# A change to a kernel

A Trainium2 kernel in raw Bass. Each change is traced through the code before it is run; then its result is given, and at the end why.

## The inputs

From the reference program:

~~~python
D_MODEL = 1024
BATCH = 1
SEQ = 256
DEPTH = 2
N_MIXERS = 2
N_A_LAYERS = (DEPTH + 1) // 2
N_B_LAYERS = DEPTH // 2
NORM_EPS = 1e-6
A_WIDTH = 2 * D_MODEL
A_GROUPS = 8
A_CHUNK = 128
A_GROUP_DIM = A_WIDTH // A_GROUPS
B_HEADS = 4
B_KEY_DIM = D_MODEL // 2
B_VAL_DIM = D_MODEL
B_HEAD_K = B_KEY_DIM // B_HEADS
B_HEAD_V = B_VAL_DIM // B_HEADS
B_GATE_RANK = 16
B_GATE_NORM = 16.0
B_CHUNK = 64
B_PROJ = 2 * B_KEY_DIM + 2 * B_VAL_DIM + B_GATE_RANK
P_HEADS = 8
P_NKEYS = 128
P_EXPERTS = P_NKEYS * P_NKEYS
P_QDIM = 256
P_HALF = P_QDIM // 2
P_TOPK = 16
P_BLOCK = 128
kernel_name = "hybrid_gmlp_gla_peer_trunk"
_drawn_inputs = setup_inputs
def setup_inputs(seed: int = 0) -> dict:
    key = jax.random.key(seed)
    ks = jax.random.split(key, 24)
    f32 = jnp.float32
    def nrm(k, shape, scale):
        return jax.random.normal(k, shape, f32) * scale
    return {
        "x": nrm(ks[0], (BATCH, SEQ, D_MODEL), 1.0),
        "norm_mix": 1.0 + nrm(ks[1], (DEPTH, D_MODEL), 0.02),
        "norm_ffn": 1.0 + nrm(ks[2], (DEPTH, D_MODEL), 0.02),
        "final_norm": 1.0 + nrm(ks[3], (D_MODEL,), 0.02),
        "a_w_in": nrm(ks[4], (N_A_LAYERS, D_MODEL, 2 * A_WIDTH), D_MODEL ** -0.5),
        "a_b_in": nrm(ks[5], (N_A_LAYERS, 2 * A_WIDTH), 0.02),
        "a_ln_g": 1.0 + nrm(ks[6], (N_A_LAYERS, A_WIDTH), 0.02),
        "a_ln_b": nrm(ks[7], (N_A_LAYERS, A_WIDTH), 0.02),
        "a_w_s": nrm(ks[8], (N_A_LAYERS, A_GROUPS, A_CHUNK, A_CHUNK), A_CHUNK ** -0.5),
        "a_b_s": 1.0 + nrm(ks[9], (N_A_LAYERS, A_GROUPS, A_CHUNK), 0.02),
        "a_w_out": nrm(ks[10], (N_A_LAYERS, A_WIDTH, D_MODEL), A_WIDTH ** -0.5),
        "b_w_in": nrm(ks[11], (N_B_LAYERS, D_MODEL, B_PROJ), D_MODEL ** -0.5),
        "b_w_g2": nrm(ks[12], (N_B_LAYERS, B_GATE_RANK, B_KEY_DIM), B_GATE_RANK ** -0.5),
        "b_b_g": nrm(ks[13], (N_B_LAYERS, B_KEY_DIM), 0.02),
        "b_norm": 1.0 + nrm(ks[14], (N_B_LAYERS, B_HEAD_V), 0.02),
        "b_w_out": nrm(ks[15], (N_B_LAYERS, B_VAL_DIM, D_MODEL), B_VAL_DIM ** -0.5),
        "p_w_q": nrm(ks[16], (DEPTH, D_MODEL, P_HEADS * P_QDIM), D_MODEL ** -0.5),
        "p_k1": nrm(ks[17], (DEPTH, P_NKEYS, P_HALF), P_HALF ** -0.5),
        "p_k2": nrm(ks[18], (DEPTH, P_NKEYS, P_HALF), P_HALF ** -0.5),
        "p_u": nrm(ks[19], (DEPTH, P_EXPERTS, D_MODEL), D_MODEL ** -0.5),
        "p_v": nrm(ks[20], (DEPTH, P_EXPERTS, D_MODEL), P_HEADS ** -0.5),
    }
def setup_inputs(seed=0):
    import zlib
    import numpy as np
    out = dict(_drawn_inputs(seed))
    spreads = {}
    factors = {'final_norm': 2.986, 'b_b_g': 6.669, 'b_norm': 3.887}
    for name, (base, spread) in spreads.items():
        noise = np.random.default_rng([zlib.crc32(name.encode()), seed]).standard_normal(out[name].shape)
        drawn = base * np.exp(spread * noise) if base else spread * noise
        out[name] = __import__('jax').numpy.asarray(drawn.astype(out[name].dtype))
    for name, factor in factors.items():
        out[name] = (out[name] * factor).astype(out[name].dtype)
    return out
~~~

## The kernel

This version passes the check below. Parts that the changes do not touch are left out, as marked.

~~~python
from contextlib import ExitStack
import numpy as np
import concourse.bass as bass
from concourse import mybir
F32 = mybir.dt.float32
F32R = mybir.dt.float32r
BF16 = mybir.dt.bfloat16
U32 = mybir.dt.uint32
U8 = mybir.dt.uint8
ALU = mybir.AluOpType
ACT = mybir.ActivationFunctionType
AX = mybir.AxisListType
P = 128
# ... lines 14 to 25 left out
B_HEADS = 4
B_HK = 128
B_HV = 256
B_KEY = B_HEADS * B_HK
B_RANK = 16
B_LEVELS = 7
# ... lines 32 to 105 left out
FIRST_LEVEL, LEVEL_ROWS = 28, 4
# ... lines 107 to 114 left out
def level_number(h, L):
    return (L + 1 if h == 1 or L == 0 else L) + (B_LEVELS + 1) * h
def level_bank(h, L):
    return 2 + (level_number(h, L) - (B_LEVELS + 1) * h - 1) % 2
# ... lines 119 to 141 left out
def trunk(nc, t, out):
    with ExitStack() as ctx:
# ... lines 144 to 200 left out
        (_, gq, gk, gcum, ed0, ed1, qe0, ke0, qe1, ke1, k_last, score_in, score_x, bv) = overlay([
            ("pad_rows", [P, ROW_SLOTS * 2 * D], F32),
            ("gq", [P, B_HEADS, P], F32),
            ("gk", [P, B_HEADS, P], F32),
            ("gcum", [P, B_HEADS, P], F32),
            ("ed0", [P, B_HEADS, P], F32),
            ("ed1", [P, B_HEADS, P], F32),
            ("qe0", [P, B_HEADS, P], F32),
            ("ke0", [P, B_HEADS, P], F32),
            ("qe1", [P, B_HEADS, P], F32),
            ("ke1", [P, B_HEADS, P], F32),
            ("k_last", [P, B_HEADS, P], F32),
            ("score_in", [P, B_HEADS, P], F32),
            ("score_x", [P, B_HEADS, P], F32),
            ("bv", [P, TT, D], F32),
        ])
        (_, br, bo) = overlay([
            ("pad_decays", [P, ROW_SLOTS * 2 * D + 5 * B_HEADS * P], F32),
# ... lines 219 to 221 left out
        ed, qe, ke = [ed0, ed1], [qe0, qe1], [ke0, ke1]
# ... lines 223 to 233 left out
        masks = sb("masks", [P, B_LEVELS + 1, P], U8)
# ... lines 235 to 240 left out
        head_ms = sb("head_ms", [P, 4, B_HEADS])
# ... lines 242 to 254 left out
        psum = ctx.enter_context(nc.psum_tensor("psum", [P, 8, BANK], F32))
# ... lines 256 to 300 left out
        gcum_done, gcum_copied, qk_copied = sem("gcum_done"), sem("gcum_copied"), sem("qk_copied")
        score_zeroed, diff_ready, decay_ready, qk_decayed, level_done, level_kept = (
            sem("score_zeroed"), sem("diff_ready"), sem("decay_ready"), sem("qk_decayed"), sem("level_done"), sem("level_kept"))
# ... lines 304 to 326 left out
        def _(sp):
            def load(src, slot):
                sp.dma_start(raw[slot][:, :], src).then_inc(raw_loaded[slot], 16)
            def stage(name, first, start, end):
                count = first + start - RAW_SLOTS + 1
# ... lines 332 to 369 left out
            for m, (name, c, h) in enumerate(WEIGHTS):
# ... lines 371 to 383 left out
                if m == PLACE["b_rv", N_BRV - 1, 1]:
                    sp.wait_ge(qk_decayed, 2 * (B_LEVELS + 1))
# ... lines 386 to 396 left out
        def _(pool):
# ... lines 398 to 452 left out
            for n in range(2 * ROWS):
# ... lines 454 to 457 left out
                if n == MASKS_AT:
                    pool.wait_ge(query_used, len(QUERIES))
                    pool.dma_start(masks[:, :, :], t["masks"]).then_inc(gla_loaded, 16)
                    pool.wait_ge(scores_done[0], len(QUERIES) // 2)
                    pool.dma_start(w_g2, t["w_g2"]).then_inc(gla_loaded, 16)
                    pool.memset(score_in[:, :, :], 0.0).then_inc(score_zeroed, 1)
                if n == 2 * PICKS + 2 * TOPK:
                    pool.wait_ge(o_done, 1)
                    pool.memset(score_in[:, :, :], 0.0).then_inc(score_zeroed, 1)
# ... lines 467 to 471 left out
        def _(act):
# ... lines 473 to 490 left out
            def turned(dst, ready, copied, first, bank):
                for half in range(2):
                    act.wait_ge(ready, first + half + 1)
                    act.activation(dst[:, 4 * half:4 * half + 4, :], psum[:, bank + half, :].rearrange("p (a b) -> p a b", a=4),
                                   ACT.Copy).then_inc(copied, 1)
            def spread_x(first, h):
                act.wait_ge(x_turned, 2 * h + first // 4 + 1)
                for kb in range(first, first + 4):
# ... lines 499 to 582 left out
                    if j == 7:
                        act.wait_ge(shared_used, c % 2 + 1)
                    elif ("w_q1", c) in HELD:
                        act.wait_ge(held_used, HELD_USES.index((c, h)) + 1)
                    else:
                        act.wait_ge(weight_used, PLACE["w_q1", c, h] + 1)
                    if j >= 2:
                        act.wait_ge(scores_done[1], j - 1)
                    act.activation(qT[:, 2 * (j % 2) + c % 2, 0:P], psum[:, query_bank(j) + c % 2, 0:P], ACT.Copy).then_inc(q_copied[1], 1)
            def head_scores(h, g):
                j = query_number(h, g)
                act.wait_ge(scores_done[1], j + 1)
                if h == 1:
                    act.wait_ge(shifted, 2 * P_HEADS + g + 1)
                act.activation(scores[:, 0, 2 * g:2 * g + 2, :].rearrange("p a b -> p (a b)"), psum[:, score_bank(j), 0:T],
                               ACT.Copy).then_inc(scores_copied[1], 1)
            def exp(j):
                _, h, g, _ = group_of(j * TOPK)
                act.wait_ge(shifted, j + 1)
                act.activation(gate[:, h, g, :], gate[:, h, g, :], ACT.Exp).then_inc(exps, 1)
                act.preload_act_table(ACT.Gelu)
            gelus = [0]
            def gelu(n, many):
                _, h, g, k = group_of(n)
                act.wait_ge(dotted, n + many)
                act.activation(acted[:, n // TOPK % 2, k:k + many], dots[:, n // TOPK % 2, k:k + many], ACT.Gelu).then_inc(gelu_done, 1)
                gelus[0] += 1
            def spread_gate(n):
                _, h, g, k = group_of(n)
                m = product_rows(n)
                act.wait_ge(gates_ready, n // TOPK + 1)
                if m >= 2 * BATCH:
                    act.wait_ge(diag_ready, m - 2 * BATCH + 1)
                act.activation(gate_diag[:, m % (2 * BATCH), :], ident, ACT.Copy, scale=gate[:, h, g, k:k + 1]).then_inc(gate_spread, 1)
            def weigh(n):
                _, h, g, k = group_of(n)
                m = product_rows(n)
                act.wait_ge(gate_spread, m + 1)
                act.wait_ge(gelu_done, gelus[0])
                if m >= DIAGS:
                    act.wait_ge(row_used, m - DIAGS + 1)
                act.activation(diag[:, m % DIAGS, :], gate_diag[:, m % (2 * BATCH), :], ACT.Copy, scale=acted[:, n // TOPK % 2, k:k + 1]).then_inc(diag_ready, 1)
            def copy_gain(number, bank):
                for d in range(2):
                    act.wait_ge(gain_spread, 2 * number + d + 1)
                    act.activation(gain_row[:, d * BANK:(d + 1) * BANK], psum[:, bank + d, :], ACT.Copy, scale=16.0).then_inc(gain_copied, 1)
            def mix(h, w):
                base = 4 + 2 * h
                if w == SUMS:
                    square(2, h)
                if w == ROOT:
                    root(2, h)
                if w == TURNED:
                    act.wait_ge(gla_loaded, 16 * N_GLA)
                    for half in range(2):
                        act.wait_ge(hn_turned[2], 2 * h + half + 1)
                        for c in range(4):
                            kb = 4 * half + c
                            ins = act.activation(hT_mix[:, kb, :], psum[:, base + half, c * P:(c + 1) * P], ACT.Copy, scale=gain_cols[:, 1, kb:kb + 1])
                        ins.then_inc(hT_mix_ready, 1)
                if w == LOW_RANK + 2:
                    act.wait_ge(ones_made, 1)
                    act.wait_ge(glr_done, h + 1)
                    act.activation(g_lrT[0:B_RANK, :], psum[0:B_RANK, base, 0:P], ACT.Copy).then_inc(glr_copied, 1)
                c = (w - FIRST_QK - 2) // 2
                if (w - FIRST_QK) % 2 == 0 and 0 <= c < N_BQK:
                    act.wait_ge(weight_used, PLACE["b_qk", c, h] + 1)
                    src = psum[:, c % 4, c // 4 * P:(c // 4 + 1) * P]
                    if c < B_HEADS:
                        act.activation(gq[:, c, :], src, ACT.Copy, scale=float(B_HK) ** -0.5).then_inc(qk_copied, 1)
                    else:
                        act.activation(gk[:, c - B_HEADS, :], src, ACT.Copy).then_inc(qk_copied, 1)
                if w == DECAY_Z:
                    act.wait_ge(la_done, h + 1)
                    act.activation(z_tmp, psum[:, base + 1, :], ACT.Abs).then_inc(la_abs, 1)
                if w == DECAY_Z + 1:
                    act.wait_ge(la_abs, h + 1)
                    act.activation(z_tmp, z_tmp, ACT.Exp, scale=-1.0).then_inc(la_exp, 1)
                    act.wait_ge(la_exp, h + 1)
                    act.activation(z_tmp, z_tmp, ACT.Ln, bias=1.0).then_inc(la_ln, 1)
# ... lines 663 to 677 stand in the diff
                        act.activation(bv[:, h, half * BANK:(half + 1) * BANK], psum[:, base + half, :], ACT.Copy).then_inc(bv_copied, 1)
                if w == SIGMOID:
                    act.wait_ge(weight_used, PLACE["b_rv", KB - 1, h] + 1)
                    act.wait_ge(level_done, level_number(h, B_LEVELS))
                    for half in range(2):
                        act.activation(bo[:, half * BANK:(half + 1) * BANK], psum[:, half, :], ACT.Sigmoid).then_inc(sig_done, 1)
                if w == OUT + 2:
                    act.wait_ge(silu_done, h + 1)
                    act.wait_ge(o_done, h + 1)
                    for d in range(B_HEADS):
                        ins = act.activation(bo[:, d * B_HV:(d + 1) * B_HV], psum[:, d // 2, (d % 2) * B_HV:(d % 2 + 1) * B_HV],
                                             ACT.Square, accum_out=head_ms[:, 0, d:d + 1])
                    ins.then_inc(o_squares, 1)
                if w == OUT + 5:
                    act.wait_ge(o_ms, h + 1)
                    act.activation(head_ms[:, 2, :], head_ms[:, 1, :], ACT.Sqrt).then_inc(o_rms, 1)
                if w == O_TURN + 2:
                    turned(hT_mix, o_turned, oT_ready, 2 * h, 2)
                if w == X_SUMS:
                    square(3, h)
                if w == X_ROOT:
                    root(3, h)
                if w == X_TURN + 2:
                    turned(hT_query, hn_turned[3], hT_query_ready, 2 * h, 2)
            def queries(at, place):
                for h, g, first in place:
                    if at == first + 3:
                        head_queries(h, g)
                    if at == first + 6:
                        head_scores(h, g)
            copy_query(1)
            copy_scores(0)
            act.preload_act_table(ACT.Exp)
            exp(0)
            copy_y(1, 1)
            for n in range(BATCH):
                if not is_added(n):
                    spread_gate(n)
            for n in range(0, 2 * ROWS, BATCH):
                gelu(n, BATCH)
                for c in range(BATCH):
                    if n + BATCH + c < 2 * ROWS and not is_added(n + BATCH + c):
                        spread_gate(n + BATCH + c)
                for c in range(BATCH):
                    if not is_added(n + c):
                        weigh(n + c)
                    at, w = n + c, (n + c) % PICKS
                    if at == 1:
                        copy_query(3)
                    if at == 3:
                        copy_scores(1)
                    if at - QUERY_COPY in QUERY_AT:
                        copy_query(QUERY_AT.index(at - QUERY_COPY))
                    if at - SCORE_COPY in QUERY_AT[1::2]:
                        copy_scores(QUERY_AT.index(at - SCORE_COPY) // 2)
                    if at == SUM_ADD:
                        square(1, 1)
                    if at == SUM_ROOT:
                        root(1, 1)
                    if at - 2 in GAIN_ROWS:
                        copy_gain(*GAIN_ROWS[at - 2])
                    queries(at, HEAD_PLACES)
                    if PICKS <= at < 3 * PICKS:
                        mix(at // PICKS - 1, w)
                    if at >= 3 * PICKS and w == SUMS:
                        square(4, 0)
                    if at >= 3 * PICKS and w == ROOT:
                        root(4, 0)
                done = n + BATCH
                j = done // TOPK + 1
                if done % TOPK == (TOPK // 2 if j != 1 else TOPK - 4) and j < GROUPS:
                    exp(j)
            act.preload_act_table(ACT.Sqrt)
            square(4, 1)
            root(4, 1)
        @block.vector
        def _(dve):
            def lo_at(n):
                dve.wait_ge(hi_ready, n + 1)
                s = split_slot(n)
# ... lines 758 to 774 left out
            def scale(i, h, load):
# ... lines 776 to 781 left out
                for half in range(2):
                    cols = slice(half * BANK, (half + 1) * BANK)
                    dve.scalar_tensor_tensor(hn[:, h, cols], x[:, h, cols], rstd[:, h:h + 1], gain_row[:, cols],
                                             ALU.mult, ALU.mult).then_inc(hn_ready[i], 1)
            def x_lo(first, h):
                dve.wait_ge(hT_hi_ready, x_number(first + 3, h))
                for kb in range(first, first + 4):
                    cols = slice(h * P, (h + 1) * P)
                    dve.scalar_tensor_tensor(hT_lo[:, kb, cols], x_block(kb, h), gain_cols[:, 0, kb:kb + 1],
                                             hT_hi[:, kb, cols].bitcast(F32), ALU.mult, ALU.subtract).then_inc(hT_lo_ready, 1)
# ... lines 792 to 799 left out
            def a_bias(j, banks):
                dve.wait_ge(tile_used, (j + 1) * KB)
                dve.wait_ge(b_in_loaded[j // 2], 16)
                for b in banks:
# ... lines 804 to 806 left out
                    dve.scalar_tensor_tensor(z[:, h, cols:cols + BANK], psum[:, 4 * (j % 2) + b, :], x_rstd[:, h:h + 1],
                                             b_in[j // 2][:, cols:cols + BANK], ALU.mult, ALU.add).then_inc(ain_biased, 1)
            v_shifted, x_scaled = {}, []
            def shift_v(h, c):
# ... lines 811 to 813 left out
                v_shifted[h, c] = did(dve.scalar_tensor_tensor(zv[:, h, cols], zv[:, h, cols], v_mean[:, h:h + 1], ln_g[:, cols],
                                                               ALU.subtract, ALU.mult))
            def scale_v(h, c):
                cols = slice(c * TILE, (c + 1) * TILE)
                after(v_shifted[h, c])
                dve.scalar_tensor_tensor(zv[:, h, cols], zv[:, h, cols], rstd[:, h:h + 1], ln_b[:, cols], ALU.mult, ALU.add).then_inc(v_normed, 1)
            def gate_u(part, h):
                dve.wait_ge(ain_gelu, 5 + 2 * part + h)
                dve.wait_ge(sv_done, 2 * part + h + 1)
                for g in range(4 * part, 4 * part + 4):
                    u = zu[:, h, g * A_GDIM:(g + 1) * A_GDIM]
                    bank, col = 4 * part + 2 * h + g % 4 // 2, (g % 2) * A_GDIM
                    dve.scalar_tensor_tensor(u, psum[:, bank, col:col + A_GDIM], b_sT[:, g:g + 1], u,
                                             ALU.add, ALU.mult).then_inc(y_ready, 1)
# ... lines 828 to 833 left out
            for n in range(2, AOUT + 2):
# ... lines 835 to 837 left out
                if n == 5:
                    dve.wait_ge(squares[0], TT)
                    dve.tensor_scalar(meansq[:, :], sumsq[:, :, 0], 1.0 / D, EPS, ALU.mult, ALU.add).then_inc(ms_ready, TT)
# ... lines 841 to 846 left out
                if step == 4:
                    dve.wait_ge(ain_gelu, 4)
                    after(did(dve.tensor_tensor(v_mean[:, :], v_sum[:, :, 0], v_sum[:, :, 1], ALU.add)))
                    after(did(dve.tensor_scalar(v_mean[:, :], v_mean[:, :], 1.0 / A_WIDTH, None, ALU.mult)))
                    dve.tensor_scalar(v_neg[:, :], v_mean[:, :], -1.0, None, ALU.mult).then_inc(v_meaned, 1)
                if step == 7:
                    shift_v(0, 0)
                if step == 8:
                    shift_v(1, 0)
                    dve.wait_ge(v_squares, TT)
                    dve.tensor_scalar(meansq[:, :], sumsq[:, :, 0], 1.0 / A_WIDTH, EPS, ALU.mult, ALU.add).then_inc(v_ms, 1)
# ... lines 858 to 909 left out
            def choose_second(j):
# ... lines 911 to 914 left out
                for ranks, cols, place in ((slice(0, WIDE_ROWS), slice(0, TOPK), slice(0, WIDE_ROWS * TOPK)),
                                           (slice(WIDE_ROWS, TOPK), slice(0, NARROW), slice(WIDE_ROWS * TOPK, CANDS))):
                    m, w = ranks.stop - ranks.start, cols.stop
                    v1 = topv[:, h, 0, ranks].unsqueeze(2).broadcast_to([P, m, w])
                    v2 = topv[:, h, 1, cols].unsqueeze(1).broadcast_to([P, m, w])
                    did(dve.tensor_tensor(cand[:, h, place].rearrange("p (a b) -> p a b", a=m), v1, v2, ALU.add))
                did(dve.tensor_copy(topi16[:, h, :, :], topi[:, h, :, :]))
            def choose_third(j):
# ... lines 923 to 928 left out
                dve.tensor_tensor(gate[:, h, g, :], candv[:, h, :], candv[:, h, 0:1].broadcast_to([P, TOPK]),
                                  ALU.subtract).then_inc(shifted, 1)
            def choose_fourth(j):
# ... lines 932 to 943 left out
                d2 = did(dve.scalar_tensor_tensor(pos[:, h, 1, :], place, float(WIDE_ROWS * TOPK), part1[:, h, :], ALU.is_lt, ALU.mult))
# ... lines 945 to 948 left out
                d2 = did(dve.tensor_tensor(look[:, 0:2, :, :], pos[:, h, :, :].unsqueeze(3).broadcast_to(full),
                                           iota.unsqueeze(1).unsqueeze(1).broadcast_to(full), ALU.is_equal))
                after(d2)
                d2 = did(dve.tensor_tensor(look[:, 0:2, :, :], look[:, 0:2, :, :], topi16[:, h, :, :].unsqueeze(2).broadcast_to(full), ALU.mult))
# ... lines 953 to 955 left out
                if j == GROUPS - 1:
                    end = slice(TOPK - LAST, TOPK)
                    for part in range(2):
                        after(did(dve.tensor_scalar(twice[:, part, :], numbers[:, h, 1, end], 2.0, float(part), ALU.mult, ALU.add)))
                        did(dve.scalar_tensor_tensor(half_ids[:, part, :], numbers[:, h, 0, end], 2.0 * NK, twice[:, part, :], ALU.mult, ALU.add))
                new = slice(TOPK // 2 if j == 0 else 0, TOPK)
                dve.scalar_tensor_tensor(ids[:, h, g, new], numbers[:, h, 0, new], float(NK), numbers[:, h, 1, new],
                                         ALU.mult, ALU.add).then_inc(ids_ready, 1)
            def choose_early():
# ... lines 965 to 974 left out
                sums = did(dve.tensor_tensor(cand[:, 0, 0:half * half].rearrange("p (a b) -> p a b", a=half),
                                             topv[:, 0, 0, 0:half].unsqueeze(2).broadcast_to(square),
                                             topv[:, 0, 1, 0:half].unsqueeze(1).broadcast_to(square), ALU.add))
                after(n8[1])
                did(dve.tensor_copy(topi16[:, 0, :, 0:half], topi[:, 0, :, 0:half]))
                after(sums)
                after(did(dve.max(candv[:, 0, 0:8], cand[:, 0, 0:half * half])))
                after(did(dve.max_index(candpos[:, 0, 0:8], candv[:, 0, 0:8], cand[:, 0, 0:half * half])))
                did(dve.tensor_scalar(part1[:, 0, 0:half], candpos[:, 0, 0:half], 3, None, ALU.logical_shift_right))
                after(did(dve.tensor_scalar(part2[:, 0, 0:half], candpos[:, 0, 0:half], half - 1, None, ALU.bitwise_and)))
                did(dve.tensor_copy(pos[:, 0, 0, 0:half], part1[:, 0, 0:half]))
                after(did(dve.tensor_copy(pos[:, 0, 1, 0:half], part2[:, 0, 0:half])))
                full = [P, 2, half, half]
                some = look[:, 0:2, 0:half, 0:half]
                after(did(dve.tensor_tensor(some, pos[:, 0, :, 0:half].unsqueeze(3).broadcast_to(full),
                                            iota[:, 0:half].unsqueeze(1).unsqueeze(1).broadcast_to(full), ALU.is_equal)))
                after(did(dve.tensor_tensor(some, some, topi16[:, 0, :, 0:half].unsqueeze(2).broadcast_to(full), ALU.mult)))
                after(did(dve.tensor_reduce(numbers[:, 0, :, 0:half], some, AX.X, ALU.add)))
                dve.scalar_tensor_tensor(ids[:, 0, 0, 0:half], numbers[:, 0, 0, 0:half], float(NK), numbers[:, 0, 1, 0:half],
                                         ALU.mult, ALU.add).then_inc(first_ids_ready, 1)
            def choose_rest():
                lists, values, _ = score_lists(0)
                after(chain[0])
                for r in range(2):
                    did(dve.match_replace(lists[r], values[r][:, 0:8], lists[r], LOWEST))
                choose_second(0)
                choose_third(0)
                choose_fourth(0)
            def gates(j):
                _, h, g, _ = group_of(j * TOPK)
                dve.wait_ge(exps, j + 1)
                after(did(dve.tensor_reduce(head_sum[:, h:h + 1], gate[:, h, g, :], AX.X, ALU.add)))
                after(did(dve.reciprocal(head_inv[:, h:h + 1], head_sum[:, h:h + 1])))
                dve.tensor_scalar(gate[:, h, g, :], gate[:, h, g, :], head_inv[:, h:h + 1], None, ALU.mult).then_inc(gates_ready, 1)
            def dot(n):
                _, h, g, k = group_of(n)
                s = n % ROW_SLOTS
                dve.wait_ge(row_loaded[s], row_turn(n))
                u = rows[s][:, 0:D]
                dve.scalar_tensor_tensor(u, u, 1.0, hn[:, h, :], ALU.mult, ALU.mult, accum_out=dots[:, n // TOPK % 2, k:k + 1]).then_inc(dotted, 1)
            def last_weight(n):
                _, h, g, k = group_of(n)
                m = added_rows(n)
                dve.wait_ge(gelu_done, n // BATCH + 1)
                dve.wait_ge(gates_ready, n // TOPK + 1)
                dve.wait_ge(row_added, m - 1)
                dve.tensor_tensor(add_weight[:, m % 2:m % 2 + 1], gate[:, h, g, k:k + 1], acted[:, n // TOPK % 2, k:k + 1], ALU.mult).then_inc(added_weight, 1)
            def add_last(n, width):
                m = added_rows(n)
                dve.wait_ge(v_loaded[n - (2 * ROWS - LAST)], 16)
                dve.wait_ge(added_weight, m + 1)
                dve.wait_ge(row_added, m)
                dve.scalar_tensor_tensor(x[:, 1, 0:width], rows[n % ROW_SLOTS][:, D:D + width], add_weight[:, m % 2:m % 2 + 1], x[:, 1, 0:width],
                                         ALU.mult, ALU.add).then_inc(row_added, 1)
            def add_row(n):
                _, h, g, k = group_of(n)
                m = added_rows(n)
                dve.wait_ge(gelu_done, n // BATCH + 1)
                dve.wait_ge(gates_ready, n // TOPK + 1)
                if m >= 2:
                    dve.wait_ge(row_added, m - 1)
                dve.tensor_tensor(add_weight[:, m % 2:m % 2 + 1], gate[:, h, g, k:k + 1], acted[:, n // TOPK % 2, k:k + 1], ALU.mult).then_inc(added_weight, 1)
                dve.wait_ge(added_weight, m + 1)
                if m >= 1:
                    dve.wait_ge(row_added, m)
                dve.scalar_tensor_tensor(x[:, h, :], rows[n % ROW_SLOTS][:, D:2 * D], add_weight[:, m % 2:m % 2 + 1], x[:, h, :],
                                         ALU.mult, ALU.add).then_inc(row_added, 1)
            def diff(h, L):
                if L >= 3:
                    dve.wait_ge(qk_decayed, (B_LEVELS + 1) * h + L - 2)
                e = ed[L % 2]
                dve.wait_ge(gcum_copied, h + 1)
                if L == 1:
                    if h == 0:
                        last = gcum[:, :, P - 1:P].broadcast_to([P, B_HEADS, P])
                        dve.tensor_tensor(e[:, :, :], last, gcum[:, :, :], ALU.subtract).then_inc(diff_ready, 1)
                    return
                m = 1 << (L - 2)
                g4 = gcum[:, :, :].rearrange("p h (b w m) -> p (h b) w m", w=2, m=m)
                e4 = e[:, :, :].rearrange("p h (b w m) -> p (h b) w m", w=2, m=m)
# ... lines 1055 to 1060 stand in the diff
                if L == 1:
                    if h == 0:
                        dve.tensor_tensor(k_last[:, :, :], gk[:, :, :], ed[1][:, :, :], ALU.mult).then_inc(qk_decayed, 1)
                    else:
                        dve.tensor_tensor(qe[1][:, :, :], gq[:, :, :], ed[1][:, :, :], ALU.mult).then_inc(qk_decayed, 1)
# ... lines 1066 to 1073 stand in the diff
                if number > 1:
                    dve.wait_ge(level_kept, number - 1)
                scored = psum[:, level_bank(h, L), :]
                if L == 1:
# ... lines 1078 to 1085 stand in the diff
                    dve.wait_ge(row_added, added_rows(PICKS * (h + 1)))
                    add_sums(2, h, base, [(row_used, product_rows(PICKS * (h + 1)))] * 2)
                if w == ROOT:
                    add_eps(2, h)
                if w == SCALED:
                    dve.wait_ge(rms_ready[2], h + 1)
                    after(did(dve.reciprocal(rstd[:, h:h + 1], rms[:, h:h + 1])))
                    for half in range(2):
                        cols = slice(half * BANK, (half + 1) * BANK)
                        dve.tensor_scalar(hn[:, h, cols], x[:, h, cols], rstd[:, h:h + 1], None, ALU.mult).then_inc(hn_ready[2], 1)
                if w == CUMSUM:
# ... lines 1097 to 1104 stand in the diff
                L = (w - FIRST_LEVEL - 8) // LEVEL_ROWS + 1
                if w == FIRST_LEVEL + 6:
                    keep(h, 0)
                if (w - FIRST_LEVEL - 8) % LEVEL_ROWS == 0 and 2 - h <= L <= B_LEVELS + 1:
                    keep(h, L)
                if w == SILU:
                    dve.wait_ge(sig_done, 2 * h + 2)
                    dve.wait_ge(level_done, level_number(h, B_LEVELS + 1))
                    for half in range(2):
                        cols = slice(half * BANK, (half + 1) * BANK)
                        dve.tensor_tensor(br[:, cols], psum[:, half, :], bo[:, cols], ALU.mult).then_inc(br_gated, 1)
                    dve.wait_ge(br_gated, 2 * h + 2)
                    r3 = br[:, :].rearrange("p (g v) -> p g v", g=B_HEADS)
                    dve.tensor_tensor(r3, r3, bnorm_row[:, :].unsqueeze(1).broadcast_to([P, B_HEADS, B_HV]), ALU.mult).then_inc(silu_done, 1)
                if w == OUT + 5:
                    dve.wait_ge(o_squares, h + 1)
                    dve.tensor_scalar(head_ms[:, 1, :], head_ms[:, 0, :], 1.0 / B_HV, EPS, ALU.mult, ALU.add).then_inc(o_ms, 1)
                if w == O_SCALED:
                    dve.wait_ge(o_rms, h + 1)
                    after(did(dve.reciprocal(head_ms[:, 3, :], head_ms[:, 2, :])))
                    dve.wait_ge(silu_done, h + 1)
                    for d in range(B_HEADS):
                        cols = slice(d * B_HV, (d + 1) * B_HV)
                        dve.scalar_tensor_tensor(bo[:, cols], psum[:, d // 2, (d % 2) * B_HV:(d % 2 + 1) * B_HV],
                                                 head_ms[:, 3, d:d + 1], br[:, cols], ALU.mult, ALU.mult).then_inc(o_ready, 1)
                if w == X_SUMS:
                    add_sums(3, h, base, [(weight_used, PLACE["b_out", N_BOUT - 1, h] + 1)] * 2)
                if w == X_ROOT:
                    add_eps(3, h)
                if w == X_TURN:
                    scale(3, h, 1)
                if w == NEXT_CHOICE:
                    choose_first((2 + h) * P_HEADS)
                if w == NEXT_CHOICE + 1:
                    choose_second((2 + h) * P_HEADS)
                if w == NEXT_CHOICE + 2:
                    choose_third((2 + h) * P_HEADS)
                if w == NEXT_CHOICE + 3:
                    choose_fourth((2 + h) * P_HEADS)
            dve.memset(g_lrT[:, :], 1.0).then_inc(ones_made, 1)
            dve.wait_ge(gain_loaded[0], 16)
            for half in range(2):
                cols = slice(half * BANK, (half + 1) * BANK)
                dve.wait_ge(sums_done, half + 1)
                dve.tensor_tensor(x[:, 0, cols], psum[:, half, :], x[:, 0, cols], ALU.add).then_inc(x_ready[1], 1)
                dve.wait_ge(x_ready[1], half + 1)
                dve.tensor_tensor(hn[:, 0, cols], x[:, 0, cols], gain_row[:, cols], ALU.mult).then_inc(gain_applied, 1)
            add_eps(1, 0)
            a_bias(A_BLOCKS - 1, (2, 3))
            dve.wait_ge(rms_ready[1], 1)
            dve.reciprocal(rstd[:, 0:1], rms[:, 0:1]).then_inc(rstd_ready, 1)
            dve.wait_ge(rstd_ready, 1)
            dve.wait_ge(gain_applied, 2)
            dve.wait_ge(hn_turned[1], 2)
            dve.tensor_scalar(hn[:, 0, :], hn[:, 0, :], rstd[:, 0:1], None, ALU.mult).then_inc(hn_ready[1], 2)
            choose_early()
            gate_u(1, 1)
            choose_rest()
            gates(0)
            for n in range(2 * ROWS):
                dot(n)
                _, h, g, k = group_of(n)
                w = n % PICKS
                j = n // TOPK + 1
                if n == SUM_ADD:
                    add_sums(1, 1, 2, [(sums_done, 3), (sums_done, 4)])
                if n == SUM_EPS:
                    add_eps(1, 1)
                if n == SUM_SCALE:
                    scale(1, 1, 0)
                if n == SUM_COPY:
                    for half in range(2):
                        dve.wait_ge(hn_turned[1], 3 + half)
                        dve.tensor_copy(hT[:, 4 * half:4 * half + 4, P:T],
                                        psum[:, 6 + half, :].rearrange("p (a b) -> p a b", a=4)).then_inc(hT_ready, 1)
                if PICKS <= n < 3 * PICKS:
                    mix(n // PICKS - 1, w)
                if n >= 3 * PICKS:
                    if w == SUMS:
                        dve.wait_ge(row_added, added_rows(3 * PICKS))
# ... lines 1185 to 1212 left out
        def _(pe):
            def product(o, a, b, start=False, stop=False):
                return pe.matmul(o, a, b, start=start, stop=stop, skip_group_check=True)
            def moving_tile(slot, ready, rest_ready, first_bank, a_hi, a_lo, start, stop, kb=None):
                pe.wait_ge(hi_ready, ready)
                for a, a_ready, first in ((a_hi, hT_hi_ready, start), (a_lo, hT_lo_ready, False)):
                    for h in range(TT):
# ... lines 1220 to 1222 left out
                        for d in range(2):
                            product(psum[:, first_bank + 2 * h + d, :], a[:, cols], tile_hi[slot][:, d * BANK:(d + 1) * BANK], start=first)
# ... lines 1225 to 1230 left out
            def half_tile(n, a_hi, a_lo, start):
                w_hi, w_lo = tile_hi[split_slot(n)], tile_lo[split_slot(n)]
                pe.wait_ge(hi_ready, n + 1)
                for a, first in ((a_hi, start), (a_lo, False)):
                    for d in range(2):
                        product(psum[:, d, :], a, w_hi[:, d * BANK:(d + 1) * BANK], start=first)
# ... lines 1237 to 1271 left out
            def turn_x(first, h):
                pe.wait_ge(x_loaded[h], 16)
                for kb in range(first, first + 4):
# ... lines 1275 to 1363 left out
            def columns(name, c, h, src, o, first=None):
# ... lines 1365 to 1367 left out
                ins.then_inc(weight_used if first is None else first, 1)
# ... lines 1369 to 1374 left out
            def head_query(h, g, part):
# ... lines 1376 to 1382 left out
                if j == 7:
                    pe.wait_ge(o_ready, 2 * B_HEADS)
# ... lines 1385 to 1396 left out
            def level(h, L):
                q, k = (gq, gk) if L == 0 else (qe[1], k_last) if L == 1 else (qe[L % 2], ke[L % 2])
                number = level_number(h, L)
                if L == 0:
                    pe.wait_ge(qk_copied, 2 * B_HEADS * (h + 1))
                else:
                    pe.wait_ge(qk_decayed, (B_LEVELS + 1) * h + L)
                if number > 2:
                    pe.wait_ge(level_kept, number - 2)
                for d in range(B_HEADS):
                    ins = product(psum[:, level_bank(h, L), d * P:(d + 1) * P], k[:, d, :], q[:, d, :], start=True, stop=True)
                ins.then_inc(level_done, 1)
            def mix(h, w):
# ... lines 1410 to 1419 left out
                if (w - FIRST_QK) % 2 == 0 and 0 <= c < N_BQK:
# ... lines 1421 to 1426 left out
                    if c >= 4:
                        pe.wait_ge(qk_copied, 2 * B_HEADS * h + c - 3)
# ... lines 1429 to 1433 left out
                if w == CUMSUM:
                    pe.wait_ge(la_ready, h + 1)
                    for d in range(B_HEADS):
# ... lines 1437 to 1439 left out
                if (w - FIRST_RV) % 2 == 0 and 0 <= c < N_BRV:
                    kb = c % KB
                    if c == 0:
                        pe.wait_ge(qk_copied, 2 * B_HEADS * (h + 1))
                    if c == KB:
                        pe.wait_ge(gcum_copied, h + 1)
                    block_row("b_rv", c, h, hT_mix[:, kb, :], 0 if c < KB else base, kb == 0, kb == KB - 1)
                if w == FIRST_LEVEL + 2:
                    level(h, 0)
                L = (w - FIRST_LEVEL - 4) // LEVEL_ROWS + 1
                if (w - FIRST_LEVEL - 4) % LEVEL_ROWS == 0 and 2 - h <= L <= B_LEVELS + 1:
                    level(h, L)
                if w == OUT:
                    pe.wait_ge(level_kept, level_number(h, B_LEVELS + 1))
                    pe.wait_ge(br_gated, 2 * h + 2)
                    pe.wait_ge(bv_copied, 2 * h + 2)
                    for d in range(B_HEADS):
# ... lines 1457 to 1459 left out
                        ins = product(o, score_in[:, d, :], bv[:, h, d * B_HV:(d + 1) * B_HV], start=h == 0, stop=True)
                    ins.then_inc(o_done, 1)
                if w == O_TURN:
                    for half in range(2):
                        pe.wait_ge(o_ready, B_HEADS * h + 2 * half + 2)
# ... lines 1465 to 1477 left out
            def queries(at, place):
                for h, g, first in place:
                    if at in (first, first + 1):
                        head_query(h, g, at - first)
                    if at == first + 4:
# ... lines 1483 to 1536 left out
def _layout(i):
# ... lines 1538 to 1545 left out
    masks = [((s ^ tk) >> j == 1) & (tk > s) for j in range(B_LEVELS)] + [s == tk]
    b_w = a["b_w_in"][0]
    v_first = np.concatenate([a["a_w_in"][0][:, A_WIDTH:], a["a_w_in"][0][:, :A_WIDTH]], axis=1)
    r = {
# ... lines 1550 to 1566 left out
        "consts": np.concatenate([(s <= tk) / 16.0, np.broadcast_to(np.arange(TOPK), (P, TOPK))], axis=1).astype(np.float32),
        "masks": np.stack(masks, axis=1).astype(np.uint8),
# ... lines 1569 to 1583 left out
~~~

## The check

Each version is built for the chip and then run in the instruction-level simulator with its race detector on. The run must end, and the outputs must be finite and agree with the reference within bounds. A version can fail by a data race, a semaphore race, a deadlock, NaN or inf, wrong values, a read of memory that it has not written, or a refusal by the build. The simulator fills memory that was never written with NaN and refuses most reads of bytes that still belong to an earlier tile. The race detector takes semaphore waits and drains, with what follows from them, as order. Queue order serves between TensorE's matmuls and transposes, except in the row-tile case below; on another engine it does not order a compute instruction's write after an earlier compute instruction's read, whatever the distance. It also counts as data races, when nothing orders them, two engines on one PSUM bank and 32-partition quadrant, reads included; two matmuls from different row tiles of one tiling mode into one bank and quadrant; and two Pool instructions in which different Q7 cores both read or both write the same 16 partitions, the cores being counted from each operand's start partition. A wait on an engine's compute instruction covers its earlier compute instructions. Most reads of SBUF or PSUM bytes last written under another tensor's name are refused, padding included.

## Change 1, to the kernel above

~~~diff
--- before.py
+++ after.py
@@ -663,15 +663,16 @@
                 if w == CUMSUM + 2:
                     act.wait_ge(gcum_done, h + 1)
                     act.activation(gcum[:, :, :].rearrange("p a b -> p (a b)"), psum[:, base, :], ACT.Copy).then_inc(gcum_copied, 1)
-                L = (w - FIRST_LEVEL) // LEVEL_ROWS + 1
-                if (w - FIRST_LEVEL) % LEVEL_ROWS == 0 and 1 <= L <= B_LEVELS + 1:
-                    e = ed[L % 2]
-                    if L == 1 and h == 1:
-                        act.wait_ge(gcum_copied, 2)
-                        act.activation(e[:, :, :], gcum[:, :, :], ACT.Exp).then_inc(decay_ready, 1)
-                    else:
-                        act.wait_ge(diff_ready, B_LEVELS * h + L)
-                        act.activation(e[:, :, :], e[:, :, :], ACT.Exp).then_inc(decay_ready, 1)
+                first = (w - FIRST_LEVEL - 1) // LEVEL_ROWS + 1
+                if (w - FIRST_LEVEL - 1) % (2 * LEVEL_ROWS) == 0 and 1 <= first <= B_LEVELS:
+                    for L in (first, first + 1):
+                        e = ed[L % 2]
+                        if L == 1 and h == 1:
+                            act.wait_ge(gcum_copied, 2)
+                            act.activation(e[:, :, :], gcum[:, :, :], ACT.Exp).then_inc(decay_ready, 1)
+                        else:
+                            act.wait_ge(diff_ready, B_LEVELS * h + L)
+                            act.activation(e[:, :, :], e[:, :, :], ACT.Exp).then_inc(decay_ready, 1)
                 if w == FIRST_RV + 2 * N_BRV:
                     act.wait_ge(weight_used, PLACE["b_rv", N_BRV - 1, h] + 1)
                     for half in range(2):
@@ -1055,6 +1056,9 @@
                 ref = g4[:, :, 0, m - 1:m].broadcast_to([P, B_HEADS * P // (2 * m), m])
                 dve.tensor_tensor(e4[:, :, 0, :], ref, g4[:, :, 0, :], ALU.subtract)
                 dve.tensor_tensor(e4[:, :, 1, :], g4[:, :, 1, :], ref, ALU.subtract).then_inc(diff_ready, 1)
+            def level_side(L, side):
+                m = 1 << (L - 2)
+                return lambda a: a.rearrange("p h (b w m) -> p h b w m", w=2, m=m)[:, :, :, side, :]
             def decayed(h, L):
                 dve.wait_ge(decay_ready, (B_LEVELS + 1) * h + L)
                 dve.wait_ge(qk_copied, 2 * B_HEADS * (h + 1))
@@ -1066,8 +1070,9 @@
                     return
                 if L >= 3:
                     dve.wait_ge(level_done, level_number(h, L - 2))
-                dve.tensor_tensor(qe[L % 2][:, :, :], gq[:, :, :], ed[L % 2][:, :, :], ALU.mult)
-                dve.tensor_tensor(ke[L % 2][:, :, :], gk[:, :, :], ed[L % 2][:, :, :], ALU.mult).then_inc(qk_decayed, 1)
+                later, sooner = (level_side(L, 1), level_side(L, 0)) if L != 3 else (lambda a: a[:, :, :],) * 2
+                dve.tensor_tensor(later(qe[L % 2]), later(gq), later(ed[L % 2]), ALU.mult)
+                dve.tensor_tensor(sooner(ke[L % 2]), sooner(gk), sooner(ed[L % 2]), ALU.mult).then_inc(qk_decayed, 1)
             def keep(h, L):
                 number = level_number(h, L)
                 dve.wait_ge(level_done, number)
@@ -1078,8 +1083,14 @@
                     dve.tensor_copy(score_x[:, :, :].rearrange("p a b -> p (a b)"), scored).then_inc(level_kept, 1)
                     return
                 dve.wait_ge(score_zeroed, h + 1)
-                mask = masks[:, B_LEVELS if L == 0 else L - 2, :].unsqueeze(1).broadcast_to([P, B_HEADS, P])
-                dve.copy_predicated(score_in[:, :, :], mask, scored.rearrange("p (a b) -> p a b", b=P)).then_inc(level_kept, 1)
+                scored = scored.rearrange("p (a b) -> p a b", b=P)
+                if L == 0:
+                    mask = masks[:, B_LEVELS, :].unsqueeze(1).broadcast_to([P, B_HEADS, P])
+                    dve.copy_predicated(score_in[:, :, :], mask, scored).then_inc(level_kept, 1)
+                    return
+                later, m = level_side(L, 1), 1 << (L - 2)
+                mask = later(masks[:, L - 2:L - 1, :]).broadcast_to([P, B_HEADS, P // (2 * m), m])
+                dve.copy_predicated(later(score_in), mask, later(scored)).then_inc(level_kept, 1)
             def mix(h, w):
                 base = 4 + 2 * h
                 if w == SUMS:
@@ -1097,8 +1108,10 @@
                     dve.wait_ge(la_ln, h + 1)
                     dve.scalar_tensor_tensor(z_la, psum[:, base + 1, :], 0.0, z_tmp, ALU.min, ALU.subtract).then_inc(la_ready, 1)
                 L = (w - FIRST_LEVEL) // LEVEL_ROWS + 1
-                if (w - FIRST_LEVEL) % LEVEL_ROWS == 0 and 1 <= L <= B_LEVELS + 1:
+                if (w - FIRST_LEVEL) % (2 * LEVEL_ROWS) == 0 and 1 <= L <= B_LEVELS:
                     diff(h, L)
+                if (w - FIRST_LEVEL - 1) % (2 * LEVEL_ROWS) == 0 and 1 <= L <= B_LEVELS:
+                    diff(h, L + 1)
                 L = (w - FIRST_LEVEL - 3) // LEVEL_ROWS + 1
                 if (w - FIRST_LEVEL - 3) % LEVEL_ROWS == 0 and 1 <= L <= B_LEVELS + 1:
                     decayed(h, L)
~~~

### Trace

1. The diff, hunk by hunk.
   - ACT `mix`: the `Exp` of `ed[L % 2]` moves from `w = FIRST_LEVEL + 4(L-1)` to pairs (L, L+1) at `FIRST_LEVEL + 1 + 8i`. It touches `ed0`, `ed1`, `diff_ready`, `gcum_copied` and `decay_ready`.
   - DVE: a new `level_side(L, side)` selects alternate runs of m = 2^(L-2) columns.
   - DVE `decayed`: the full products into `qe[L % 2]` and `ke[L % 2]` become half products, `later` for q and `sooner` for k, except at L = 3.
   - DVE `keep`: the predicated copy for L >= 2 covers only side 1 of `score_in`, the mask and the PSUM bank.
   - DVE `mix`: `diff` runs in pairs, at `FIRST_LEVEL + 8i` and `FIRST_LEVEL + 8i + 1`.

2. The new trips, with `FIRST_LEVEL = 28`, `LEVEL_ROWS = 4`, `B_LEVELS = 7`. On ACT, `(w - 29) % 8 == 0` gives w = 29, 37, 45, 53 with `first` = 1, 3, 5, 7, hence L = 1..8. At w = 61 `first` is 9 and is refused. On DVE, w = 28, 36, 44, 52 give `diff` L = 1, 3, 5, 7. At w = 29, 37, 45, 53 the variable L is still `(w - 28) // 4 + 1`, which is 1, 3, 5, 7, so `diff(h, L + 1)` runs L = 2, 4, 6, 8. All eight levels are produced in order.

3. Do the counts still match? For h = 0 `diff` increments `diff_ready` for L = 1..8, ending at 8. For h = 1 the L = 1 call returns early, so L = 2 brings it to 9, and ACT waits for `7*1 + 2 = 9`. The last is L = 8 with 15, and `7 + 8 = 15`. `decay_ready` gains 8 per half, and `decayed` waits for `8h + L`. The counts agree.

4. Can the earlier `diff` overwrite an `ed` buffer still in use? `diff(0, 3)` at w = 36 writes `ed[1]`; `decayed(0, 1)` ran at w = 31, and `if L >= 3: dve.wait_ge(qk_decayed, (B_LEVELS + 1) * h + L - 2)` waits for 1. `diff(0, 4)` at w = 37 writes `ed[0]` and waits for 2, given by `decayed(0, 2)` at w = 35. `diff(0, 8)` at w = 53 waits for 6, given at w = 51. The same wait, through `decay_ready`, orders it after ACT's earlier in-place `Exp`. For h = 1, `diff(1, 2)` waits for `gcum_copied` >= 2; that copy follows `gcum_done`, which follows PE's wait on `la_ready` 2, a DVE increment issued after all of half 0's `decayed` calls. A wait on an engine's compute instruction covers its earlier compute instructions. The h = 1, L = 1 `Exp` into `ed[1]` has the same `gcum_copied` wait. No race appears in `ed`.

5. Could the pairing deadlock? ACT at w = 29 needs `diff_ready` from DVE's w = 28 and 29. At those rows `diff(h, 1)` and `diff(h, 2)` need only `gcum_copied`, given earlier by ACT at `CUMSUM + 2`. At w = 37 `diff(h, 4)` needs `qk_decayed` 8h + 2, set at DVE's w = 35 from the pair ACT finished at w = 29. The printed row work, such as `add_row`, waits for the batch gelu, and ACT issues `gelu(n, BATCH)` before the mixes of that batch. Some DVE loop lines are left out; the printed ones form no cycle.

6. Are the new views legal and the values meant? At L = 2, m = 1 and `gq` becomes [128, 4, 64, 1]; at L = 8, m = 64 and it is [128, 4, 1, 64]. The partition stays in dim 0, as the Trainium skill's SBUF page requires. The mask slice [128, 1, 128] becomes [128, 1, P/(2m), m] and broadcasts over 4 heads. The host mask `((s ^ tk) >> j == 1) & (tk > s)` with j = L - 2 has tk with bit j set and s with it clear. `level` makes rows from k columns (s) and columns from q columns (t). Only side 1 of t and side 0 of s are selected, so the restricted copy keeps every wanted element and wrong unselected products are harmless as values.

7. Who reads the halves that are no longer written? PE `level` is unchanged: `k[:, d, :], q[:, d, :]` with `(qe[L % 2], ke[L % 2])` for L >= 2. Each matmul reads all 128 columns of both operands, mask or no mask. So each buffer needs a full first write under its own name.

8. The odd buffers, h = 0. L = 1 writes only `k_last`, and `level` skips L = 1 by `2 - h <= L`. L = 3 is the first use of `qe1` and `ke1`, and the exception `if L != 3 else (lambda a: a[:, :, :],) * 2` writes all 128 columns of each head. L = 5 and 7 then leave older but written halves behind. In half 1, L = 1 writes `qe[1]` in full and pairs it with `k_last`. The odd pair closes.

9. The even buffers, h = 0. L = 0 uses `gq` and `gk`. L = 2 is the first level to use `qe0` and `ke0`, and it is not in the exception. Its writes are `later(qe[0])`, columns 1, 3, ..., 127 of each head, and `sooner(ke[0])`, columns 0, 2, ..., 126. Does something fill the rest? The printed memsets cover `score_in` and `g_lrT`; the other `decayed` writes go to `k_last` and `qe[1]`. The diff adds no memset. Columns 0, 2, ... of `qe0` and 1, 3, ... of `ke0` therefore have no writer among the `decayed` writes up to L = 2. Both tensors come from `overlay`; bytes not yet written under their names hold another tensor's data or nothing, and both states are refused on reading.

10. The reader of those bytes: PE at `(w - 28 - 4) % 4 == 0` with L = 2, w = 36 of half 0, runs `level(0, 2)`. It waits for `qk_decayed` >= 2, which the half writes satisfy, and then reads `ke0[:, 0, 0:128]` and `qe0[:, 0, 0:128]`. Half of each operand is not among what `decayed(0, 2)` wrote. The predicate in `keep` acts only after this read and cannot excuse it.

11. Remaining reuse: L = 4 rewrites `qe0` and `ke0` behind `level_done` for L = 2, and `keep` still waits for `level_done` and `score_zeroed`. These close.

12. Weighing: schedule, counts, masks and views hold. In `decayed`, the full-width write was given to the odd pair's first use at L = 3 but not to the even pair's at L = 2. The first matmul of level 2 in half 0 meets this on every schedule, ahead of any output. If the bytes had never been written they would be NaN, yet still a read of unwritten memory, and the mask would keep them out of `score_in`. The forecast is a refused read at that matmul.

Verdict before the run: it reads memory that it has not written, or goes out of bounds (chance of passing: 6 in 100).

### Result

The version passed the check. It also gave the right result on a Trainium2 chip.

## Why change 1 passed

A near version read memory that it had not written, or went out of bounds:

~~~text
RuntimeError: Attempt to read data for sbuf tensor ke1 (id: 113) accessed memory that's potentially conflicting with
  - early_q0 (line 155, 
~~~

From that version to this one:

~~~diff
--- before.py
+++ after.py
@@ -1071,5 +1071,5 @@
                 if L >= 3:
                     dve.wait_ge(level_done, level_number(h, L - 2))
-                later, sooner = level_side(L, 1), level_side(L, 0)
+                later, sooner = (level_side(L, 1), level_side(L, 0)) if L != 3 else (lambda a: a[:, :, :],) * 2
                 dve.tensor_tensor(later(qe[L % 2]), later(gq), later(ed[L % 2]), ALU.mult)
                 dve.tensor_tensor(sooner(ke[L % 2]), sooner(gk), sooner(ed[L % 2]), ALU.mult).then_inc(qk_decayed, 1)
~~~

The riskiest place is `decayed`, which from L = 2 on, except at L = 3, writes only half of each operand while `level` multiplies all 128 columns.

The values hold. The score at (s, t) depends only on column s of k and column t of q. The host mask `(tk > s)` with bit j differing selects t on side 1 and s on side 0, exactly the halves written. Leftover bytes reach only scores that `keep` does not copy.

The checker's ownership rule is separate. The near version halved every level from L = 2 on and was refused on `ke1`, bytes potentially conflicting with `early_q0`. The message names no instruction; the first `ke1` reader is likely `level(0, 3)`. The cure is `if L != 3 else (lambda a: a[:, :, :],) * 2`: L = 3 now writes `qe1` and `ke1` in full, in both halves. Later odd levels leave bytes already written under the right name.

`qe0` and `ke0` at L = 2 are still written in alternate single elements (m = 1), and neither version's reported result refuses them. The left-out lines make `z_la` a view of `qe0` and `z_tmp` a view of `ke0`, so the writes to these at `w` = 19 to 24 had already filled both in full under their own names. On the chip the values argument suffices, and the chip run was right.

The trace in hindsight. Step 9 went wrong. It held that "both states are refused on reading" for `qe0` and `ke0`, and step 10 made that a certain failure. The rule came from the end of step 7, that each buffer needs a full first write under its own name; `qe0` and `ke0` had theirs through `z_la` and `z_tmp`, so the claim in step 12 that level 2 fails on every schedule is false too. There is no gap in bytes: the printed `scalar_tensor_tensor` into `z_la`, a view of `qe0`, fills columns 0, 2, ... of `qe0` before `level(0, 2)`. What was assumed is that nothing but `decayed` had written `qe0` and `ke0`. The printed code gave a hint: the exception is aimed at L = 3 and leaves L = 2 alone. That hint alone does not say what had filled `qe0` and `ke0`.

Step 8 closed the odd pair too briefly. `pad_decays` spans the five tensors `gq` to `ed1`, so `br` and `bo` likely lie over `qe0` to `ke1`. `ke1` therefore needs its full write again in half 1; the L = 3 exception, which does not test h, supplies it. Step 6 was right that the unselected products are harmless as values, and the final step gave that too little weight.

To carry over. When a change writes only half of a matmul operand, check separately that the consumed scores use only written columns and that the checker accepts the full-width read. A masked result settles the first, and the second needs the remaining bytes to have been last written under the operand's own name, a view of it included.
